# A change to a kernel

A Trainium2 kernel in raw Bass. Each change is traced through the code before it is run; then its result is given, and at the end why.

## The inputs

From the reference program:

~~~python
D_MODEL = 1024
BATCH = 1
SEQ = 256
DEPTH = 2
DEC_BATCH = 8
DEC_SEQ = 4
PAST_LEN = 1024
PAGE_SIZE = 128
HEAD_DIM = 64
MIX_W = D_MODEL
CONV_CH = MIX_W // 4
CONV_WIDTH = 31
ATTN_GROUPS = ((128, 1), (512, 4), (2048, 16))
HEADS_PER_GROUP = (MIX_W - CONV_CH) // 2 // HEAD_DIM // len(ATTN_GROUPS)
ATTN_HEADS = HEADS_PER_GROUP * len(ATTN_GROUPS)
ATTN_W = ATTN_HEADS * HEAD_DIM
ATTN_SCALE = HEAD_DIM ** -0.5
RWKV_HEADS = (MIX_W - CONV_CH - ATTN_W) // HEAD_DIM
RWKV_W = RWKV_HEADS * HEAD_DIM
LORA_DECAY = 64
LORA_AAA = 64
LORA_GATE = 128
LNX_EPS = 64e-5
ROPE_THETA = 10000.0
MEM_TOKENS = 256
XATTN_HEADS = 4
XATTN_HEAD_DIM = D_MODEL // XATTN_HEADS
D_FF = 2816
NORM_EPS = 1e-6
A_COLS = 2 * CONV_CH
B_COLS = 3 * ATTN_W
C_COLS = 3 * RWKV_W + LORA_DECAY + LORA_AAA + LORA_GATE
IN_COLS = A_COLS + B_COLS + C_COLS
F32 = jnp.float32
kernel_name = 'hymba_conv_dilated_rwkv7_macaron_step'
~~~

The reference program's inputs, by name, type and shape:

~~~text
x_prompt: float32 [1, 256, 1024]
x_sample: float32 [8, 4, 1024]
cache_conv: float32 [2, 8, 30, 256]
cache_win1_k: float32 [2, 8, 128, 2, 64]
cache_win1_v: float32 [2, 8, 128, 2, 64]
cache_win2_k: float32 [2, 8, 512, 2, 64]
cache_win2_v: float32 [2, 8, 512, 2, 64]
cache_win3_k: float32 [2, 8, 1024, 2, 64]
cache_win3_v: float32 [2, 8, 1024, 2, 64]
state_shift: float32 [2, 8, 1408]
state_wkv: float32 [2, 8, 6, 64, 64]
cache_mem_k: float32 [2, 8, 256, 4, 256]
cache_mem_v: float32 [2, 8, 256, 4, 256]
mem_prompt: float32 [1, 256, 1024]
ffn1_norm: float32 [2, 1024]
ffn1_w_gate: float32 [2, 1024, 2816]
ffn1_w_up: float32 [2, 1024, 2816]
ffn1_w_down: float32 [2, 2816, 1024]
mix_norm: float32 [2, 1024]
w_in: float32 [2, 1024, 3072]
w_out: float32 [2, 1024, 1024]
conv_w: float32 [2, 31, 256]
conv_b: float32 [2, 256]
conv_ln_g: float32 [2, 256]
conv_ln_b: float32 [2, 256]
rwkv_shift_mix: float32 [2, 1408]
rwkv_w0: float32 [2, 384]
rwkv_w_up: float32 [2, 64, 384]
rwkv_a0: float32 [2, 384]
rwkv_a_up: float32 [2, 64, 384]
rwkv_g_up: float32 [2, 128, 384]
rwkv_k_k: float32 [2, 384]
rwkv_k_a: float32 [2, 384]
rwkv_r_k: float32 [2, 6, 64]
rwkv_lnx_g: float32 [2, 384]
rwkv_lnx_b: float32 [2, 384]
xattn_norm: float32 [2, 1024]
mem_norm: float32 [2, 1024]
xattn_w_q: float32 [2, 1024, 1024]
xattn_w_kv: float32 [2, 1024, 2048]
xattn_w_o: float32 [2, 1024, 1024]
ffn2_norm: float32 [2, 1024]
ffn2_w_gate: float32 [2, 1024, 2816]
ffn2_w_up: float32 [2, 1024, 2816]
ffn2_w_down: float32 [2, 2816, 1024]
final_norm: float32 [1024]
~~~

## The kernel

This version passes the check below. Parts that the changes do not touch are left out, as marked.

~~~python
from contextlib import ExitStack
import numpy as np
import concourse.bass as bass
from concourse import mybir
F32 = mybir.dt.float32
F32R = mybir.dt.float32r
ALU = mybir.AluOpType
ACT = mybir.ActivationFunctionType
AX_X = mybir.AxisListType.X
P = 128
DEPTH, D_MODEL, D_FF = 2, 1024, 2816
TP, DEC_BATCH, DEC_SEQ = 256, 8, 4
TS = DEC_BATCH * DEC_SEQ
T = TP + TS
PAST_LEN = 1024
MEM = 256
KT = D_MODEL // P
FT = D_FF // P
HD = 64
TAPS = 31
HIST = TAPS - 1
GROUPS = ((128, 1), (512, 4), (2048, 16))
G = len(GROUPS)
CACHED = tuple(min(w, PAST_LEN) for w, _ in GROUPS)
ATTN_SCALE, X_SCALE = HD ** -0.5, 256 ** -0.5
NORM_EPS, CONV_EPS, LNX_EPS = 1e-6, 1e-5, 64e-5
HALF_DECAY = 0.5 * float(np.exp(-0.5))
NEG = -1e30
J = 3
LEVELS = (2, 4, 8, 16, 32)
HC = 2 * J * HD
CHUNKS = 7 * 32 + 8
K_BANKS = (1, 2, 3, 6, 0, 7)
V_BANKS = (6, 7, 6, 7, 0, 1, 2, 3)
LORA_AT, NORM_AT, SPREAD_AT = 11, 13, 17
SPREAD_BANKS = (4, 5, 7)
RAW = 6
IN_BANKS = tuple((n + 4) % 7 for n in range(7))
C_LO, C_G, C_K, C_R, C_V = 0, 1, 2, 5, 8
NC_TILES = 11
IN_TILES = 24
IN_SEQ = (10, 11, 12, 13, 14, 15, *range(10), *range(16, IN_TILES))
SLAB = 2048
NSLOT = 4
MEMK_EARLY = 6
K_EARLY = 4
EARLY = KT // 2
# ... lines 48 to 53 stand in the diff
          ("memk", 8), ("memv", 8), ("o", 4), ("ffn2", 33))
UNIT = SLAB // 2
NW = 3
VALUE_ORDER = (4, 5, 0, 1, 2, 3, 6, 7)
CACHES = ("wink", "winv", "memk", "memv")
ORDER = [(_name, _i) for _name, _n in STAGES for _i in range(_n)]
ORDER.remove(("out", 0))
ORDER.insert(ORDER.index(("wink", 0)), ("out", 0))
_first = ORDER.index(("in", 0))
ORDER[_first:_first + IN_TILES // 2] = [("in", _t // 2) for _t in IN_SEQ[::2]]
for _i in range(K_EARLY // 2):
    ORDER.remove(("kv", _i))
    ORDER.insert(ORDER.index(("q", 0)), ("kv", _i))
for _i in range(MEMK_EARLY):
    ORDER.remove(("memk", _i))
    ORDER.insert(ORDER.index(("kv", _i + K_EARLY // 2)) + 1, ("memk", _i))
PARKED = tuple(("memv", _i) for _i in range(4))
PARKED_BEHIND = {("kv", 4): (0, 1, 2), ("kv", 7): (3,)}
for _key in PARKED:
    ORDER.remove(_key)
NSLAB = len(ORDER)
ORDER += PARKED
SLAB_AT = {key: n for n, key in enumerate(ORDER)}
UNITS, NUNIT, UNIT_OF_SLAB = {}, 0, {}
for _n, (_name, _i) in enumerate(ORDER):
    if _name not in CACHES:
        UNITS.setdefault(_name, NUNIT)
        UNIT_OF_SLAB[_n] = NUNIT
        NUNIT += 2
def kv_unit(i):
    return UNIT_OF_SLAB[SLAB_AT["kv", i // 2]] + i % 2
SLAB_OF_UNIT = {u + half: (n, half) for n, u in UNIT_OF_SLAB.items() for half in range(2)}
RUN_ENDS = (UNITS["out"], UNITS["o"], NUNIT)
EXTRA = UNITS["out"] + NW
EXTRA_AT = 16384
ROUNDS = NSLAB // NSLOT
REST = NSLAB - ROUNDS * NSLOT
ARENA = 23910
NSTORE = 9
PAR, NPAR = {}, 0
for _name, _n in (("ffn1", 8), ("mix", 8), ("xattn", 8), ("mem", 8), ("ffn2", 8), ("final", 8), ("conv_w", 2 * TAPS),
                  ("conv_b", 2), ("conv_g", 2), ("conv_beta", 2), ("shift", NC_TILES), ("w0", J), ("a0", J),
                  ("k_k", J), ("k_a", J), ("r_k", J), ("lnx_g", J), ("lnx_b", J), ("state_shift", NC_TILES * 8),
                  ("lora", 2 * J * P)):
    PAR[_name] = NPAR
    NPAR += _n
CON, NCON = {}, 0
for _name, _n in (("ident", P), ("ones", P), ("heads", P), ("turn", P), ("cos", T), ("sin", T), ("mask", 2 * G * TP),
                  ("mask_s", G * (P + TS)), ("ident64", HD), ("level1", 2 * HD), ("levels", len(LEVELS) * HD), ("strict", P), ("upper", P),
                  ("s_masks", 6 * TS), ("s_batch", DEC_BATCH), ("scan", J * T), ("spread", P)):
    CON[_name] = NCON
    NCON += _n
def constants():
    c = np.zeros((P, NCON), np.float32)
    def put(name, a, rows=P):
        a = np.asarray(a, np.float32).reshape(rows, -1)
        c[:rows, CON[name]:CON[name] + a.shape[1]] = a
    i = np.arange(P)
    put("ident", np.eye(P))
    put("ones", np.ones((P, P)))
    put("heads", i[:, None] // HD == i[None] // HD)
    turn = np.zeros((P, P))
    for m in range(P):
        turn[m + 32 if m % HD < 32 else m - 32, m] = -1.0 if m % HD < 32 else 1.0
    put("turn", turn)
    half = HD // 2
    inv = np.power(np.float32(10000.0), -np.arange(half, dtype=np.float32) / np.float32(half)).astype(np.float32)
    pos = np.concatenate([np.arange(TP), np.tile(PAST_LEN + np.arange(DEC_SEQ), DEC_BATCH)]).astype(np.float32)
    ang = (inv[i % half][:, None] * pos[None]).astype(np.float32)
    put("cos", np.cos(ang))
    put("sin", np.sin(ang))
# ... lines 125 to 154 left out
    put("s_batch", i[:TS, None] // DEC_SEQ == np.arange(DEC_BATCH)[None], rows=TS)
# ... lines 156 to 166 left out
    def done(self, ins, name=None):
        if ins is not self.last:
            self.n += 1
            ins.then_inc(self.sem, 1)
            self.last = ins
        if name is not None and self.recording:
            assert self.at.setdefault(name, self.n) == self.n, name
        return ins
# ... lines 175 to 183 left out
    def value(self, l, name):
        return l * self.total + (self.total + (self.known.get(name, 1) if self.known else 1))
# ... lines 186 to 189 left out
def program(nc, x_in, mem_in, stream, small, consts, conv_hist, wkv_in, copies, outs, known=None):
    (y_out, conv_out, kv_out, shift_out, wkv_p_out, wkv_s_out, memk_out, memv_out) = outs
    known = known or {}
    with ExitStack() as ctx:
# ... lines 194 to 210 left out
        con = sb("con", [P, NCON])
# ... lines 212 to 219 left out
        arena = sb("arena", [P, ARENA])
        arena_at = nc.sbuf_base - ARENA * 4
        def c(name, n, rows=P, at=0):
            return con[0:rows, CON[name] + at:CON[name] + at + n]
# ... lines 224 to 302 left out
        tok = take(3, J * P)
        blocks1 = [xs[:, 0:8, :].rearrange("p c t -> p (c t)")[:, i * HC:(i + 1) * HC] for i in range(6)]
        lab, tm, xm, lo, ym, corner = zip(blocks0, blocks1)
        toks = [tok, h_free[:, J + 1:, :].rearrange("p c t -> p (c t)").rearrange("p (k c) -> p k c", k=3)]
# ... lines 307 to 313 left out
        def vsel(b):
            part, at = ((0, 0), (1, 4), (2, 7))[(b >= 4) + (b >= 7)]
            return vsel_parts[part][0:TS, b - at, :]
# ... lines 317 to 319 left out
        tok2 = take(3, J * P)
# ... lines 321 to 325 left out
        vtok = tok[:, 0:2, :].rearrange("p c (g d) -> p c g d", g=G)
        vtok_s = tok[:, 2, :].rearrange("p (g d) -> p g d", g=G)
# ... lines 328 to 349 left out
        pool_done = sem("pool_done")
# ... lines 351 to 364 left out
        TL, VL, SL, PL = (Line(s, known.get(n)) for s, n in ((tensor_done, "t"), (vector_done, "v"), (scalar_done, "s"),
                                                             (pool_done, "p")))
# ... lines 367 to 372 left out
        def _(sp):
            first, gains = CON["turn"], PAR["conv_w"]
# ... lines 375 to 381 left out
            sp.dma_start(con[:, 0:first], consts[:, 0:first]).then_inc(start_landed, 16)
            flat = stream.rearrange("l n p c -> (l n) p c")
            for l in range(DEPTH):
                for n in range(0 if l else 1, NSLAB):
# ... lines 386 to 392 left out
                    if l == 0 and n == NSLOT + 4:
                        sp.dma_start(con[:, first:], consts[:, first:]).then_inc(con_landed, 16)
# ... lines 395 to 398 left out
                        sp.wait_ge(tensor_done, TL.value(l, reader))
                        if i == 3:
                            sp.wait_ge(stored, store_value(l, "memk"))
                        sp.dma_start(parked[i], stream[l, NSLAB + i]).then_inc(parked_landed[i], 16)
                    if n % 5 == 4 and n // 5 < len(copies):
                        src, dst = copies[n // 5]
                        sp.dma_start(dst[l], src[l]).then_inc(copied, 16)
            per = KT // Y_PARTS
            for part in range(Y_PARTS):
                k = slice(part * per, (part + 1) * per)
                sp.wait_ge(vector_done, VL.value(DEPTH - 1, ("final", "h", k.stop - 1)))
                sp.dma_start(y_out[:, k], h[:, k]).then_inc(y_stored, 16)
            sp.wait_ge(copied, 16 * 6 * DEPTH)
            sp.wait_ge(y_stored, 16 * Y_PARTS)
        @block.gpsimd
        def _(pool):
            n_stores = [0]
            def store(dst, src, name):
                pool.dma_start(dst, src).then_inc(stored, 16)
                n_stores[0] += 1
                stores[name] = n_stores[0]
            def presum(l, tag, n):
                for k in range(1, n):
                    pool.wait_ge(scalar_done, SL.value(l, (tag, "sq", k)))
                    if k > 1:
                        pool.wait_ge(pool_done, PL.value(l, (tag, "added", k - 1)))
                    PL.done(nc.gpsimd.tensor_tensor(sq[:, 0, :], sq[:, 0, :], sq[:, k, :], ALU.add), (tag, "added", k))
            pool.sem_inc(pool_done, PL.total)
            nc.gpsimd.memset(hid[:, FT - 1, :], 0.0).then_inc(cleared, 1)
            for l in range(DEPTH):
                n_stores[0] = 0
                PL.begin_layer()
                presum(l, "ffn1", PRESUM["ffn1"])
                if l == 0:
                    pool.wait_ge(con_landed, 48)
                presum(l, "mix", EARLY)
                pool.wait_ge(vector_done, VL.value(l, ("ffn1", "x", KT - 1)))
                pool.wait_ge(tensor_done, TL.value(l, ("ffn1", "down", 1)))
                pool.dma_start(us4[:, :, :, 0:HIST], conv_hist[l]).then_inc(layer_landed, 16)
                pool.wait_ge(vector_done, VL.value(l, "kk_rec"))
                par = par_all[:, l, :]
                def products(tap):
                    for ch in range(2):
                        w = par[:, PAR["conv_w"] + ch * TAPS + tap:PAR["conv_w"] + ch * TAPS + tap + 1]
                        bias = par[:, PAR["conv_b"] + ch:PAR["conv_b"] + ch + 1]
                        out = (prod[:, tap % 2, ch, :] if tap else ycv[:, ch, :])[:, 0:TP]
                        if tap:
                            p_ = nc.gpsimd.tensor_scalar(out, up[:, ch, tap:tap + TP], w, None, ALU.mult)
                        else:
                            p_ = nc.gpsimd.tensor_scalar(out, up[:, ch, tap:tap + TP], w, bias, ALU.mult, ALU.add)
                        PL.done(p_)
                    PL.done(p_, ("products", tap))
                products(0)
                products(1)
                for tap in range(1, POOL_TAPS):
                    if tap + 1 < POOL_TAPS:
                        if tap > 1:
                            pool.wait_ge(pool_done, PL.value(l, ("summed", tap - 1)))
                        products(tap + 1)
                    pool.wait_ge(pool_done, PL.value(l, ("products", tap)))
                    if tap > 1:
                        pool.wait_ge(pool_done, PL.value(l, ("summed", tap - 1)))
                    PL.done(nc.gpsimd.tensor_tensor(ycv[:, :, 0:TP], ycv[:, :, 0:TP], prod[:, tap % 2, :, 0:TP], ALU.add), ("summed", tap))
                pool.wait_ge(scalar_done, SL.value(l, ("u", 1)))
                pool.dma_start(memx, mem_in).then_inc(mem_landed, 16)
                store(conv_out[l, :, :, 0:HIST], up[:, :, TP:TP + HIST], "conv_p")
                store(conv_out[l, :, :, HIST:].rearrange("p a (b t) -> p a b t", b=DEC_BATCH)[:, 0],
                      us4[:, 0, :, DEC_SEQ:], "conv_s0")
                store(conv_out[l, :, :, HIST:].rearrange("p a (b t) -> p a b t", b=DEC_BATCH)[:, 1],
                      us4[:, 1, :, DEC_SEQ:], "conv_s1")
# ... lines 469 to 474 stand in the diff
                pool.wait_ge(scalar_done, SL.value(l, ("in", IN_TILES - 1)))
                store(kv_out[l], qkv[:, G:3 * G, :], "kv")
                pool.wait_ge(vector_done, VL.value(l, ("state", 1)))
                store(wkv_p_out[l], st, "wkv_p")
                pool.wait_ge(vector_done, VL.value(l, "wkv_s"))
                store(wkv_s_out[l], wkv_s, "wkv_s")
                pool.wait_ge(vector_done, VL.value(l, ("x_out", 0)))
                pool.wait_ge(stored, store_value(l, "wkv_s"))
                PL.done(nc.gpsimd.memset(qz, 0.0), "qz_clear")
                presum(l, "xattn", PRESUM["xattn"])
                pool.wait_ge(scalar_done, SL.value(l, ("kx", KT - 1)))
                store(memk_out[l], kx, "memk")
                pool.wait_ge(scalar_done, SL.value(l, ("vx", 7)))
                pool.wait_ge(tensor_done, TL.value(l, "oxs"))
                store(memv_out[l], vx, "memv")
                presum(l, "ffn2", PRESUM["ffn2"])
            assert n_stores[0] == NSTORE
            presum(DEPTH - 1, "final", EARLY)
            pool.wait_ge(stored, 16 * NSTORE * DEPTH)
        def landed(l, n):
            s = n % NSLOT
            per = ROUNDS + (s < REST)
            return slab_landed[s], l * (16 * per) + 16 * (n // NSLOT + 1)
        def raw_unit(u):
            n, half = SLAB_OF_UNIT[u]
            return slots[:, n % NSLOT, half * UNIT:(half + 1) * UNIT]
        def next_unit(u):
            if EXTRA - NW <= u <= EXTRA:
                return u + NW + 1 if u < EXTRA else None
            return u + NW if all(not u < end <= u + NW for end in RUN_ENDS) else None
        def unit_before(u):
            return u - NW - (EXTRA < u <= EXTRA + NW)
        def w_slot(l, u):
            return (l * (NUNIT - 1) + u - (u > EXTRA)) % NW
        def w_halves(l, u):
            if u == EXTRA:
                return w_more
            return w_hi[:, w_slot(l, u), :], w_lo[:, w_slot(l, u), :]
        def next_or_own(l, tag, k):
            return (l - 1, "next") if tag == "ffn1" and k < EARLY else (l, tag)
        def ffn_banks(t):
            return ((4, 5), (6, 3))[t] if t < 2 else ((t % 2) * 2, (t % 2) * 2 + 1)
        def unit_head(u):
            return u // 2
        def sample_out(a):
            return a[:, :, TP:T].rearrange("p (h a) c -> p a h c", a=2)
        def head_columns():
            return bank[4][:, 0:2 * P].rearrange("p (a h c) -> p a h c", a=2, h=4)
        def reached(l, line, name):
            return line.sem, line.value(l, name)
        @block.tensor
        def _(pe):
            pe.sem_inc(tensor_done, TL.total)
            mm = nc.tensor.matmul
            pe.wait_ge(cleared, 1)
            for _ in range(WARM_UP):
                mm(bank[0][:, 0:64], hid[:, FT - 1, 0:P], hid[:, FT - 1, 0:64], start=True, stop=True)
            free = [None] * 8
            for l in range(DEPTH):
                TL.begin_layer()
                def claim(b, released_by):
                    if free[b] is not None:
                        pe.wait_ge(*free[b])
                    free[b] = reached(l, *released_by)
                def arrived(n):
                    if n >= NSLAB:
                        pe.wait_ge(parked_landed[n - NSLAB], 16 * l + 16)
                        return parked[n - NSLAB]
                    pe.wait_ge(*landed(l, n))
                    return slots[:, n % NSLOT, :]
# ... lines 545 to 551 left out
                def sum_squares(tag, n=T, squares=sq):
# ... lines 553 to 556 left out
                    if first > 1:
                        pe.wait_ge(pool_done, PL.value(l, (tag, "added", first - 1)))
# ... lines 559 to 653 left out
                for j in range(J):
# ... lines 655 to 657 left out
                    TL.done(mm(bank[b][:, 0:T], con[r_, CON["spread"]:CON["spread"] + P], kk_rows[r_], start=True, stop=True),
# ... lines 659 to 680 left out
                def token_rows(ct, kind, b):
                    claim(b, (SL, ("tok", ct, kind)))
# ... lines 683 to 685 left out
                    TL.done(i, ("tok", ct, kind))
                def diag_pair(ct, kind, banks):
                    for hh in range(2):
                        claim(banks[hh], (VL, ("diag", ct, 1)) if kind else (SL, ("lab", ct)))
                    for j in range(J):
                        lhs, rhs = (tile(a, j, ct) for a in pair_of[kind])
                        for e in range(2):
                            for hh in range(2):
                                own = slice(e * HD, (e + 1) * HD)
                                if kind == 0 and e == 1:
                                    o = bank[banks[hh]][own, 0:HC].rearrange("p (o c) -> p o c", o=2)[:, :, j * HD:(j + 1) * HD]
                                    r = hh_rows(rhs, hh).rearrange("p (o c) -> p o c", o=2)
                                else:
                                    o = bank[banks[hh]][own, (J + j) * HD:(J + j + 1) * HD]
                                    r = hh_rows(rhs, hh)[:, own]
                                i = mm(o, hh_rows(lhs, hh)[:, own], r, start=True, stop=True)
# ... lines 702 to 730 left out
                def right_sides(ct):
                    claim(6, (SL, ("r", ct)))
                    pe.wait_ge(scalar_done, SL.value(l, ("tok", ct, 2)))
# ... lines 734 to 754 left out
                def outputs_and_state(ct):
# ... lines 756 to 758 left out
                    pe.wait_ge(scalar_done, SL.value(l, ("tok", ct, 1)))
# ... lines 760 to 826 left out
                for kind, src in enumerate((b_p, k_p, None)):
                    claim(2 + kind, (SL, ("tok", 2, kind)))
# ... lines 829 to 831 left out
                    TL.done(i, ("tok", 2, kind))
                claim(5, (SL, ("o", 2)))
                pe.wait_ge(wkv_landed, 16 * l + 16)
                for j in range(J):
                    for b_ in range(DEC_BATCH):
                        col = TP + b_ * DEC_SEQ
                        for hh in range(2):
                            o = 2 * (j * TS + b_ * DEC_SEQ)
                            i = mm(bank[5][hh * HD:(hh + 1) * HD, o:o + 2 * DEC_SEQ].rearrange("p (q t) -> p q t", q=2),
                                   hh_rows(wkv_s[:, j, b_], hh), hh_rows(ar[:, :, j, col:col + DEC_SEQ], hh),
                                   start=j == 0 and b_ == 0, stop=False, skip_group_check=True)
                    if j == J - 1:
                        TL.done(i, "s_r0")
                    else:
                        turn(2 + j)
                def value_rows(ct):
                    n, rows = (P, slice(ct * P, (ct + 1) * P)) if ct < 2 else (TS, slice(TP, T))
                    claim(4, (SL, ("vtok", ct)))
                    for g in range(G):
                        i = nc.tensor.transpose(bank[4][0:n, g * P:(g + 1) * P], qkv[:, 2 * G + g, rows], ident)
                    TL.done(i, ("vtok", ct))
                def conv_mean(ch):
                    if ch == 0:
                        claim(2, (VL, "conv_mean"))
                        pe.wait_ge(vector_done, VL.value(l, "conv_p"))
                        pe.wait_ge(vector_done, VL.value(l, ("conv_s", 1)))
                    i = mm(bank[2][:, 0:T], ones, ycv[:, ch, :], start=ch == 0, stop=ch == 1)
                    if ch:
                        TL.done(i, ("conv", "mean"))
                value_rows(0)
                claim(0, (SL, "s_y"))
                claim(1, (VL, "s_x"))
                for hh in range(2):
                    pe.wait_ge(vector_done, VL.value(l, ("s_masked", hh)))
                for hh in range(2):
                    for j in range(J):
                        s_ = slice(j * TS, (j + 1) * TS)
                        i = mm(bank[0][0:TS, (hh * J + j) * TS:(hh * J + j + 1) * TS], sm[0:TS, hh, 1, s_], sm[0:TS, hh, 2, s_],
                               start=True, stop=True)
                TL.done(i, "s_y")
                turn(4)
                pe.wait_ge(scalar_done, SL.value(l, "s_y"))
                for hh in range(2):
                    for j in range(J):
                        s_ = slice(j * TS, (j + 1) * TS)
                        i = mm(bank[1][0:TS, (hh * J + j) * TS:(hh * J + j + 1) * TS], sm[0:TS, hh, 0, s_], sy[0:TS, hh, s_],
                               start=True, stop=True)
                TL.done(i, "s_xinc")
                value_rows(1)
                claim(6, (SL, ("r", 2)))
                pe.wait_ge(scalar_done, SL.value(l, "s_r0"))
                pe.wait_ge(scalar_done, SL.value(l, ("tok", 2, 2)))
                for j in range(J):
                    o = bank[6][0:TS, j * P:(j + 1) * P]
                    mm(o, tmp_s[:, j * TS:(j + 1) * TS], ident, start=True, stop=False, skip_group_check=True)
                    for hh in range(2):
                        i = mm(o[:, hh * HD:(hh + 1) * HD], sm[0:TS, hh, 3, j * TS:(j + 1) * TS],
                               tok2[0:TS, 2, j * P + hh * HD:j * P + (hh + 1) * HD], start=False, stop=True,
                               skip_group_check=True)
                TL.done(i, ("r", 2))
                turn(5)
                claim(7, (SL, ("u", 2)))
                pe.wait_ge(scalar_done, SL.value(l, ("r", 2)))
                pe.wait_ge(vector_done, VL.value(l, "s_x"))
                for j in range(J):
                    for hh in range(2):
                        s_ = slice(j * P + hh * HD, j * P + (hh + 1) * HD)
                        i = mm(bank[7][0:TS, s_], sm[0:TS, hh, 2, j * TS:(j + 1) * TS], rm2[0:TS, s_], start=True, stop=True)
                TL.done(i, ("u", 2))
                value_rows(2)
                pe.wait_ge(scalar_done, SL.value(l, ("u", 2)))
                for j in range(J):
                    for n in range(2):
                        for hh in range(2):
                            s_ = slice(j * P + hh * HD, j * P + (hh + 1) * HD)
                            oo = state_reads(1)[hh * HD:(hh + 1) * HD, j * DEC_BATCH:(j + 1) * DEC_BATCH]
                            i = mm(oo, tok2[0:TS, 2, s_] if n else um2[0:TS, s_],
# ... lines 909 to 917 stand in the diff
                        for hh in range(2):
                            o, s_ = bank[b][hh * HD:(hh + 1) * HD, :], slice(j * P + hh * HD, j * P + (hh + 1) * HD)
                            if n == 0:
                                mm(o, tok2[0:TS, 0, s_], usel[0:TS, :, s_], start=True, stop=False, skip_group_check=True)
                                continue
                            for part, at in zip(vsel_parts, (0, 4 * HD, 7 * HD)):
                                nb = part.shape[1]
                                i = mm(o[:, at:at + nb * HD], tok2[0:TS, 1, s_], part[0:TS, :, s_], start=False, stop=True,
                                       skip_group_check=True)
                    TL.done(i, ("s_state", j))
                def conv_variance():
                    claim(7, (SL, "conv_std"))
                    pe.wait_ge(scalar_done, SL.value(l, "conv_sq"))
                    for ch in range(2):
                        i = mm(bank[7][:, 0:T], ones, yc2[:, ch, :], start=ch == 0, stop=ch == 1)
                    TL.done(i, ("conv", "var"))
                def ln_mean():
                    for j in range(J):
                        b = (3, 5, 6)[j]
                        claim(b, (VL, ("ln_mu", j)))
                        pe.wait_ge(scalar_done, SL.value(l, ("o", 2)))
                        TL.done(mm(bank[b][:, 0:T], heads, oT[:, j, :], start=True, stop=True), ("ln_mu", j))
                def ln_variance():
                    claim(3, (SL, "ln_std"))
                    pe.wait_ge(scalar_done, SL.value(l, "ln_sq"))
                    for j in range(J):
                        i = mm(bank[3][j * 32:(j + 1) * 32, 0:T], heads[:, HD - 16:HD + 16], tmp_ln[:, j, :], start=True, stop=True)
                    TL.done(i, "ln_var")
                def ln_spread():
                    for j in range(J):
                        b = (7, 4, 5)[j]
                        claim(b, (VL, ("ln_scaled", j)))
                        pe.wait_ge(vector_done, VL.value(l, "ln_rec"))
                        r_ = slice(j * 32, (j + 1) * 32)
                        TL.done(mm(bank[b][:, 0:T], con[r_, CON["spread"]:CON["spread"] + P], ln_rows[r_], start=True, stop=True),
                                ("ln_spread", j))
                conv_mean(0)
                conv_mean(1)
                ln_mean()
                next_states(0)
                conv_variance()
                ln_variance()
                next_states(1)
                ln_spread()
                next_states(2)
                def scores(u):
                    hh, qt = divmod(u, 2)
                    n = (qt + 1) * P
                    r_ = slice(hh * HD, (hh + 1) * HD)
                    for g in range(G):
                        b = (2 * u) % 4 if qt == 0 or g < 2 else (2 * u) % 4 + 1
                        if g == 0 or (g == 2 and qt == 1):
                            claim(b, (VL, ("masked", u, int(g == 2))))
                        o = g * n if (qt == 0 or g < 2) else 0
                        i = mm(bank[b][:, o:o + n], qkv[r_, g, qt * P:(qt + 1) * P], qkv[r_, G + g, 0:n], start=True, stop=True)
                        if (qt == 1 and g == 1) or g == 2:
                            TL.done(i, ("scores", u, int(g == 2)))
                def turn_probs(u):
                    hh, qt = divmod(u, 2)
                    for kt in range(qt + 1):
                        claim(4 + kt, (SL, ("pT", u, kt)))
                        pe.wait_ge(vector_done, VL.value(l, ("probs", u)))
                        for g in range(G):
                            i = nc.tensor.transpose(bank[4 + kt][:, g * P:(g + 1) * P],
                                                    sp_[:, u % 2, g * (qt + 1) * P + kt * P:g * (qt + 1) * P + (kt + 1) * P], ident)
                        TL.done(i, ("pT", u, kt))
                def apply_probs(u):
                    hh, qt = divmod(u, 2)
                    b = 6 + hh
                    claim(b, (SL, ("attn", u)))
                    for g in range(G):
# ... lines 989 to 1100 left out
                def sample_scores(b_):
                    if b_ == 0:
                        pe.wait_ge(vector_done, VL.value(l, ("qx", KT - 1)))
                        claim(4, (SL, ("xexp", 8)))
                    w = arrived(SLAB_AT["memk", b_]).rearrange("p (d m) -> p d m", d=KT)
                    for half in range(2):
                        for hd in range(4):
                            dt = 2 * hd + half
                            i = mm(bank[4][hd * 32:(hd + 1) * 32, 0:MEM], qz[:, dt, b_ * 32:(b_ + 1) * 32], w[:, dt, :],
                                   start=b_ == 0 and half == 0, stop=b_ == DEC_BATCH - 1 and half == 1, skip_group_check=True)
                    TL.done(i, ("slab", SLAB_AT["memk", b_]))
                    if b_ == DEC_BATCH - 1:
# ... lines 1113 to 1141 left out
                for b_ in range(MEMK_EARLY, DEC_BATCH):
                    sample_scores(b_)
# ... lines 1144 to 1165 left out
                def sample_values(batches):
                    for b_ in batches:
                        if b_ == VALUE_ORDER[0]:
                            claim(5, (SL, "oxs"))
                            pe.wait_ge(scalar_done, SL.value(l, ("xpT", 8)))
                        w = arrived(SLAB_AT["memv", b_]).rearrange("p (k c) -> p k c", k=2)
                        for kt in range(2):
                            for hd in range(4):
                                i = mm(bank[5][hd * 32:(hd + 1) * 32, 0:256], pz[:, kt, b_ * P + hd * 32:b_ * P + (hd + 1) * 32],
                                       w[:, kt, hd * 256:(hd + 1) * 256], start=b_ == VALUE_ORDER[0] and kt == 0,
                                       stop=b_ == VALUE_ORDER[-1] and kt == 1, skip_group_check=True)
                        TL.done(i, ("slab", SLAB_AT["memv", b_]))
# ... lines 1178 to 1203 left out
            pe.wait_ge(pool_done, PL.value(l, ("final", "added", EARLY - 1)))
# ... lines 1205 to 1210 left out
        def _(act):
# ... lines 1212 to 1220 left out
            def next_layer(l):
                at = min(l + 1, DEPTH - 1)
                def unit(u):
                    if l == DEPTH - 1:
                        copy(idle[:, u:u + 1], con[:, CON["ones"]:CON["ones"] + 1], ("next", "hi_w", u))
# ... lines 1226 to 1245 left out
            for l in range(DEPTH):
# ... lines 1247 to 1258 left out
                def root(tag, rs_, n):
                    SL.done(fn(warm, con[:, CON["ones"]:CON["ones"] + 1], ACT.Sqrt))
# ... lines 1261 to 1382 left out
                def token_rows(ct, kind, b):
                    act.wait_ge(tensor_done, TL.value(l, ("tok", ct, kind)))
                    copy(toks[ct][:, kind], bank[b][:, 0:J * P], ("tok", ct, kind))
                for ct in range(2):
                    b = 4 * ct + 2
                    act.wait_ge(vector_done, VL.value(l, ("diag", ct, 0)))
                    copy(lab[ct].rearrange("p (h c) -> p h c", h=2), banks8[:, b:b + 2, HC // 2:HC])
                    copy(corner[ct][HD:P].rearrange("p (h c) -> p h c", h=2), banks8[HD:P, b:b + 2, 0:HC // 2], ("lab", ct))
                def level_y(ct, m):
                    r_ = slice(0, P) if m < len(LEVELS) else slice(0, HD)
                    act.wait_ge(tensor_done, TL.value(l, ("y", ct, m)))
                    copy(ym[ct][r_], bank[4 * ct][r_, 0:HC], ("y", ct, m))
                def heads6(a):
                    return a.rearrange("p (h c) -> p h c", h=2 * J)
                def own_blocks(ct):
                    act.wait_ge(vector_done, VL.value(l, ("x", ct, len(LEVELS) - 1)))
                    for e in range(2):
                        own = slice(e * HD, (e + 1) * HD)
                        copy(xfull[ct][own, :, own], heads6(xm[ct])[own])
                def last_block(ct):
                    act.wait_ge(tensor_done, TL.value(l, ("xinc", ct, len(LEVELS))))
                    copy(xfull[ct][0:HD, :, HD:P], heads6(bank[4 * ct + 1][0:HD, 0:HC]), ("xfull", ct))
                def right_sides(ct):
                    act.wait_ge(tensor_done, TL.value(l, ("r", ct)))
                    copy(rm, bank[6][:, 0:J * P], ("r", ct))
                def solved(ct):
                    act.wait_ge(tensor_done, TL.value(l, ("u", ct)))
                    copy(um, bank[7][:, 0:J * P], ("u", ct))
                def outputs(ct):
                    act.wait_ge(tensor_done, TL.value(l, ("o_state", ct)))
                    copy(oT[:, :, ct * P:(ct + 1) * P], bank[4][:, 0:J * P].rearrange("p (j t) -> p j t", j=J), ("o", ct))
                for m in range(len(LEVELS)):
                    level_y(0, m)
                    level_y(1, m)
                    if m == 3:
                        token_rows(0, 2, 2)
                        token_rows(0, 0, 3)
                    elif m == 4:
                        token_rows(0, 1, 2)
                level_y(0, len(LEVELS))
                act.wait_ge(vector_done, VL.value(l, "zeroed"))
                own_blocks(0)
                level_y(1, len(LEVELS))
                last_block(0)
                right_sides(0)
                own_blocks(1)
                last_block(1)
                solved(0)
                token_rows(1, 2, 0)
                outputs(0)
                token_rows(1, 0, 7)
                token_rows(1, 1, 2)
                right_sides(1)
                solved(1)
                outputs(1)
                for kind in range(3):
                    act.wait_ge(tensor_done, TL.value(l, ("tok", 2, kind)))
                    copy(tok2[0:TS, kind], bank[2 + kind][0:TS, 0:J * P], ("tok", 2, kind))
                act.wait_ge(tensor_done, TL.value(l, "s_r0"))
                copy(tmp_s.rearrange("p (g t) -> p g t", t=DEC_SEQ), state_reads(0), "s_r0")
                def value_rows(ct):
                    act.wait_ge(tensor_done, TL.value(l, ("vtok", ct)))
                    if ct < 2:
                        copy(vtok[:, ct], bank[4][:, 0:G * P].rearrange("p (g c) -> p g c", g=G), ("vtok", ct))
                    else:
                        copy(vtok_s[0:TS], bank[4][0:TS, 0:G * P].rearrange("p (g c) -> p g c", g=G), ("vtok", ct))
                value_rows(0)
                act.wait_ge(tensor_done, TL.value(l, "s_y"))
                copy(sy[0:TS], bank[0][0:TS, 0:2 * J * TS].rearrange("p (h c) -> p h c", h=2), "s_y")
                def select(name, dst, src, batches):
                    for b_ in batches:
# ... lines 1454 to 1474 stand in the diff
                act.wait_ge(vector_done, VL.value(l, ("ln_mu", J - 1)))
                SL.done(fn(tmp_ln, oT, ACT.Square), "ln_sq")
                act.wait_ge(tensor_done, TL.value(l, ("conv", "var")))
                SL.done(fn(yc2[:, 0, :], bank[7][:, 0:T], ACT.Sqrt, bias=CONV_EPS, scale=1.0 / 256), "conv_std")
                act.wait_ge(tensor_done, TL.value(l, "ln_var"))
                SL.done(fn(ln_rows, bank[3][0:J * 32, 0:T], ACT.Sqrt, bias=LNX_EPS, scale=1.0 / HD), "ln_std")
                act.wait_ge(vector_done, VL.value(l, "conv_norm"))
                for ch in range(2):
                    SL.done(fn(yc2[:, ch, :], ycv[:, ch, :], ACT.Tanh, scale=0.5, bias=half_beta[:, ch:ch + 1]),
                            "conv_tanh" if ch else None)
                def probs(u):
                    qt = u % 2
                    n = G * (qt + 1) * P
                    act.wait_ge(vector_done, VL.value(l, ("nmax", u)))
                    SL.done(fn(sp_[:, qt, 0:n], sp_[:, qt, 0:n], ACT.Exp, scale=ATTN_SCALE, bias=astat[:, 1, u:u + 1],
                               accum_out=astat[:, 2, u:u + 1]), ("exp", u))
                def turned(u):
                    for kt in range(u % 2 + 1):
                        act.wait_ge(tensor_done, TL.value(l, ("pT", u, kt)))
                        copy(spT[:, u % 2, :, kt, :], bank[4 + kt][:, 0:G * P].rearrange("p (g c) -> p g c", g=G), ("pT", u, kt))
                def attended(u):
                    hh, qt = divmod(u, 2)
                    act.wait_ge(tensor_done, TL.value(l, ("attn", u)))
                    r_ = slice(hh * HD, (hh + 1) * HD)
                    copy(h[r_, 2:2 + G, qt * P:(qt + 1) * P], bank[6 + hh][r_, 0:G * P].rearrange("p (g c) -> p g c", g=G),
                         ("attn", u))
                def memory_squares(tiles):
                    for k in tiles:
                        square("mem", memx, MEM, k, hm)
                probs(0)
                probs(1)
                turned(0)
                act.wait_ge(vector_done, VL.value(l, "rwkv_out"))
                copy(h_hi[:, 0:2, :], h[:, 0:2, :])
                copy(h_hi[:, 5:5 + J, :], h[:, 5:5 + J, :], "mix_hi")
                attended(0)
                probs(2)
                turned(1)
                act.wait_ge(mem_landed, 16 * l + 16)
                memory_squares(range(2))
                attended(1)
                memory_squares(range(2, 4))
                probs(3)
                memory_squares(range(4, 6))
                turned(2)
                memory_squares(range(6, KT))
                attended(2)
                turned(3)
                act.wait_ge(vector_done, VL.value(l, ("nmax", 4)))
                SL.done(fn(ss[0:64], ss[0:64], ACT.Exp, scale=ATTN_SCALE, bias=astat[0:64, 1, 4:5],
                           accum_out=astat[0:64, 2, 4:5]), ("exp", 4))
                attended(3)
                act.wait_ge(tensor_done, TL.value(l, "psn"))
                copy(psn[0:TS], bank[4][0:TS, 0:G * 64].rearrange("p (g c) -> p g c", g=G), "psn")
                act.wait_ge(vector_done, VL.value(l, "p_clear"))
                ps = bank[3][:, 0:G * 64].rearrange("p (g e d h t) -> p g e d h t", g=G, e=2, d=4, h=2)
                copy(p_own[:, :, :, 0:8], bank[3][:, 0:64].rearrange("p (e d c) -> p e d c", e=2, d=4))
                for hh in range(2):
                    copy(p_own[:, :, :, 32 + 4 * hh:32 + 4 * hh + 100:33], ps[:, 1, :, :, hh])
                    for t2 in range(2):
                        o = 160 + 4 * hh + 34 * t2
                        copy(p_own[:, :, :, o:o + 2], ps[:, 2, :, :, hh, 2 * t2:2 * t2 + 2], "psT" if (hh, t2) == (1, 1) else None)
                act.wait_ge(scalar_done, SL.value(l, ("attn", 3)))
                copy(h_hi[:, 2:2 + G, 0:TP], h[:, 2:2 + G, 0:TP], "attn_hi_p")
                def memory_hi(tiles):
                    for k in tiles:
                        act.wait_ge(vector_done, VL.value(l, ("mem", "h", k)))
                        copy(hm_hi[:, k, :], hm[:, k, :], ("mem", "h_hi", k))
                root("mem", mem_rs, MEM)
                memory_hi(range(2))
                act.wait_ge(tensor_done, TL.value(l, "s_out"))
# ... lines 1546 to 1644 left out
        def _(dve):
# ... lines 1646 to 1672 left out
            for l in range(DEPTH):
# ... lines 1674 to 1769 left out
                def shifted(t):
                    dve.wait_ge(scalar_done, SL.value(l, ("in", t)))
                    D(stt(xs[:, t, 0:TP], f_p[:, t, 0:TP], pr("shift", t), xs[:, t, 0:TP], ALU.mult, ALU.add))
                    own = bt(xs[:, t, TP:T])
                    D(stt(own, f_s[:, t, :, 0:DEC_SEQ], pr("shift", t), own, ALU.mult, ALU.add), ("xs", t))
# ... lines 1775 to 1800 left out
                def conv_samples(ch):
# ... lines 1802 to 1806 left out
                    own = ycv[:, ch, TP:T]
                    D(nc.vector.tensor_reduce(own, conv_s[ch].rearrange("p b t k -> p (b t) k"), AX_X, ALU.add))
                    settle()
                    D(ts(own, own, pr("conv_b", ch), None, ALU.add), ("conv_s", ch))
# ... lines 1811 to 1941 left out
                def taps(first, stop):
                    for tap in range(first, stop):
                        settle()
                        for ch in range(2):
                            src = up[:, ch, tap:tap + TP]
                            if tap == POOL_TAPS:
# ... lines 1948 to 1965 left out
                taps(POOL_TAPS, POOL_TAPS + 2)
# ... lines 1967 to 1969 left out
                taps(POOL_TAPS + 2, POOL_TAPS + 4)
# ... lines 1971 to 1973 left out
                def own(g, hh):
                    return qkv[hh * HD:(hh + 1) * HD, g, TP:T].rearrange("p (d e t) -> p e d t", e=2, t=DEC_SEQ)
                def query_rows():
                    dve.wait_ge(pool_done, PL.value(l, "q_clear"))
                    q6 = qbd.rearrange("p g (e d h t) -> p g e d h t", e=2, d=4, h=2)
                    for hh in range(2):
                        r_ = slice(hh * HD, (hh + 1) * HD)
                        for g in range(G):
                            D(cp(q6[r_, g, :, :, hh], own(g, hh)))
                        D(cp(q_own[r_, :, :, 4 * hh:4 * hh + 4], own(0, hh)))
                        D(cp(q_own[r_, :, :, 32 + 4 * hh:32 + 4 * hh + 100:33], own(1, hh)))
                        for t2 in range(2):
                            o = 160 + 4 * hh + 34 * t2
                            D(cp(q_own[r_, :, :, o:o + 2], own(2, hh)[:, :, :, 2 * t2:2 * t2 + 2]),
# ... lines 1988 to 2005 left out
                taps(POOL_TAPS + 4, TAPS)
                settle()
                dve.wait_ge(pool_done, PL.value(l, ("summed", POOL_TAPS - 1)))
# ... lines 2009 to 2118 left out
                for t in range(KT):
# ... lines 2120 to 2123 left out
                    if t == 0:
                        dve.wait_ge(pool_done, PL.value(l, "qz_clear"))
# ... lines 2126 to 2181 left out
        return {"t": (TL.at, TL.per_layer()), "v": (VL.at, VL.per_layer()), "s": (SL.at, SL.per_layer()),
                "p": (PL.at, PL.per_layer()), "stores": stores}
# ... lines 2184 to 2252 left out
def build(nc, arrays, known):
# ... lines 2254 to 2256 left out
    for g in (1, 2, 3):
        for n in "kv":
            size = (CACHED[g - 1] - DEC_SEQ) * P
            dst = nc.dram_tensor(f"out_win{g}{n}", (DEPTH, DEC_BATCH, size), F32, kind="ExternalOutput").ap()
# ... lines 2261 to 2301 left out
~~~

## The check

Each version is built for the chip and then run in the instruction-level simulator with its race detector on. The run must end, and the outputs must be finite and agree with the reference within bounds. A version can fail by a data race, a semaphore race, a deadlock, NaN or inf, wrong values, a read of memory that it has not written, or a refusal by the build. The simulator fills memory that was never written with NaN and refuses most reads of bytes that still belong to an earlier tile.

## Change 1, to the kernel above

~~~diff
--- before.py
+++ after.py
@@ -48,6 +48,7 @@
 PRESUM = {"ffn1": KT - 1, "mix": EARLY, "xattn": KT - 1, "ffn2": KT - 1}
 EARLY_UNITS = 2
 POOL_TAPS = 23
+POOL_SELECTS = 4
 WARM_UP = 12
 Y_PARTS = 4
 STAGES = (("ffn1", 33), ("in", 12), ("wink", 4), ("winv", 4), ("out", 4), ("q", 4), ("kv", 8),
@@ -469,6 +470,11 @@
                 pool.wait_ge(tensor_done, TL.value(l, "s_r0"))
                 PL.done(nc.gpsimd.memset(q_rows, 0.0))
                 PL.done(nc.gpsimd.memset(qbd, 0.0), "q_clear")
+                pool.wait_ge(scalar_done, SL.value(l, ("tok", 2, 2)))
+                pool.wait_ge(pool_done, PL.value(l, ("summed", POOL_TAPS - 1)))
+                for b_ in range(POOL_SELECTS, DEC_BATCH):
+                    own = con[0:TS, CON["s_batch"] + b_:CON["s_batch"] + b_ + 1]
+                    PL.done(nc.gpsimd.tensor_scalar(vsel(b_), tok2[0:TS, 2, :], own, None, ALU.mult), ("v_sel", b_))
                 pool.wait_ge(vector_done, VL.value(l, "shift_out"))
                 store(shift_out[l], shift_o, "shift")
                 pool.wait_ge(vector_done, VL.value(l, "roped"))
@@ -909,9 +915,8 @@
                                    bt(sm[0:TS, hh, 4 + n, j * TS:(j + 1) * TS]), start=False, stop=n == 1, skip_group_check=True)
                 TL.done(i, "s_o")
                 def next_states(j):
-                    for n in "vu":
-                        pe.wait_ge(scalar_done, SL.value(l, (n + "_sel", DEC_BATCH - 1)))
-                    pe.wait_ge(scalar_done, SL.value(l, ("v_sel", 6)))
+                    pe.wait_ge(scalar_done, SL.value(l, ("u_sel", DEC_BATCH - 1)))
+                    pe.wait_ge(pool_done, PL.value(l, ("v_sel", DEC_BATCH - 1)))
                     b = (0, 1, 2)[j]
                     claim(b, (VL, ("s_state", j)))
                     for n in range(2):
@@ -1454,21 +1459,19 @@
                         own = con[0:TS, CON["s_batch"] + b_:CON["s_batch"] + b_ + 1]
                         SL.done(fn(dst(b_), src, ACT.Copy, scale=own), (name, b_))
                 act.wait_ge(scalar_done, SL.value(l, ("tok", 2, 2)))
-                select("v_sel", vsel, tok2[0:TS, 2, :], range(4))
+                select("v_sel", vsel, tok2[0:TS, 2, :], range(2))
                 act.wait_ge(tensor_done, TL.value(l, ("r", 2)))
                 copy(rm2[0:TS], bank[6][0:TS, 0:J * P], ("r", 2))
                 value_rows(1)
-                select("v_sel", vsel, tok2[0:TS, 2, :], range(7, DEC_BATCH))
                 act.wait_ge(tensor_done, TL.value(l, ("u", 2)))
                 copy(um2[0:TS], bank[7][0:TS, 0:J * P], ("u", 2))
+                select("v_sel", vsel, tok2[0:TS, 2, :], range(2, POOL_SELECTS))
                 act.wait_ge(scalar_done, SL.value(l, ("u", 2)))
                 select("u_sel", lambda b_: usel[0:TS, b_, :], um2[0:TS], range(2))
                 act.wait_ge(tensor_done, TL.value(l, "s_o"))
                 for j in range(J):
                     copy(bt(oT[:, j, TP:T]), state_reads(1)[:, j * DEC_BATCH:(j + 1) * DEC_BATCH], ("o", 2) if j == J - 1 else None)
                 value_rows(2)
-                act.wait_ge(pool_done, PL.value(l, ("summed", POOL_TAPS - 1)))
-                select("v_sel", vsel, tok2[0:TS, 2, :], range(4, 7))
                 select("u_sel", lambda b_: usel[0:TS, b_, :], um2[0:TS], range(2, DEC_BATCH))
                 act.wait_ge(vector_done, VL.value(l, "conv_mean"))
                 SL.done(fn(yc2, ycv, ACT.Square), "conv_sq")
~~~

### Trace

1. The hunks in order.
 - New constant `POOL_SELECTS = 4`.
 - Pool stream, after `"q_clear"`: two waits (`scalar_done` at `("tok", 2, 2)`, `pool_done` at `("summed", POOL_TAPS - 1)`), then four `tensor_scalar` products into `vsel(4)` to `vsel(7)`, counted on `pool_done`.
 - PE `next_states`: the scalar waits on `v_sel` 7 and 6 become one pool wait on `v_sel` 7; the wait on `u_sel` 7 stays.
 - Activation stream: `v_sel` 0..1 stay first, 2..3 move behind the `um2` copy, 4..7 go, and so does the wait on `summed`.

2. Which bytes do the four Pool trips write? `vsel` picks `((0, 0), (1, 4), (2, 7))[(b >= 4) + (b >= 7)]`. For b=4 the sum is 1: part 1, index 0. For b=6 it is part 1, index 2. For b=7 the sum is 2: part 2, index 0. Each write covers rows 0:32 and J*P = 384 columns. Activation writes b=0,1 and then 2,3, all in part 0, so all eight selections are made exactly once.

3. Are the operands legal? `tok2[0:TS, 2, :]` is 32 x 384 in SBUF, the target is the same shape in the SBUF parts, and `own` is a 32 x 1 column of `con`. GpSimd touches no PSUM here. The form matches the convolution's `tensor_scalar(out, ..., w, None, ALU.mult)`. The product is what ACT Copy with `scale=own` gave: a row times 0 or 1. Legality and values close.

4. Has `con` arrived? `s_batch` comes after `turn` in the table, so it belongs to `con[:, first:]`, which increments `con_landed`. Pool has `pool.wait_ge(con_landed, 48)` at l=0, long before. This read closes.

5. Is `tok2[:, 2]` written first? Activation runs kinds 0, 1, 2 of `copy(tok2[0:TS, kind], bank[2 + kind]..., ("tok", 2, kind))`, and the new Pool wait names kind 2. Its `SL` name exists. The read is ordered after the copy.

6. Part 1 had a reason to wait: the old Activation lines waited on `summed` at tap 22 before selecting 4..6. The two-tap product buffer shows slices `[:, tap % 2, ch, :]` cut to 0:TP; if its full rows are T = 288 long, it holds 2*2*288 = 1152 columns, exactly 3*384. So part 1 plausibly lies on `prod`. Trace: tap 1 adds `prod[:, 1]`; a middle tap 11 writes product 12 after `summed` 10; tap 22 adds `prod[:, 0]` and marks `("summed", 22)`. The Trainium skill's GPSIMD page warns that consecutive Pool instructions are no barrier between Q7 cores. The new line `pool.wait_ge(pool_done, PL.value(l, ("summed", POOL_TAPS - 1)))` supplies the semaphore wait, so part 1 closes against Pool's own reads.

7. Part 2, b=7. Previously Activation wrote it after `("r", 2)` and `("vtok", 1)` had come from PE. Pool has now waited only for `s_r0`, `("tok", 2, 2)` and `summed`. Could the bytes be in use by something that PE reads between `s_r0` and `("r", 2)`? The visible reads there are `qkv`, `sm`, `sy`, `tmp_s`, `tok2` and the constant `ident`. `tmp_s` holds 3*32 = 96 columns and `tok2` is itself the source; neither is a natural 384-column home. The old place between two PE waits also looks like filler for an idle Activation slot. The definition of `vsel_parts` is left out, so this ordering is neither proved nor broken by a printed line.

8. Do the four Pool writes conflict with one another? They go to four distinct 384-column rows. Source and scalar are read-only. No wait among them is needed.

9. Does PE see everything? `next_states(0)` waits for `u_sel` 7 on Activation. That is the last selection there, so the value of `scalar_done` includes `v_sel` 0..3 before it. The pool wait at `v_sel` 7 counts the increments of 4, 5, 6 as well. PE then reads `part[0:TS, :, s_]` for all three parts. Read after write closes for every batch.

10. Counters: `PL.done` adds one per distinct instruction, and each name `("v_sel", 4..7)` is marked once per layer. `SL` keeps names for 0..3 only; the visible waits on `SL` for 6 and 7 are gone. Layer totals come from the recorded run, so the four extra increments shift later Pool values consistently. No printed wait uses a literal `pool_done` value.

11. Could there be a cycle? Pool at `v_sel` waits for Activation's `("tok", 2, 2)`, which needs PE's transposes before `s_r0`; Pool had already waited for `s_r0`. `summed` is earlier on Pool itself. PE's `next_states` waits for Pool, and Pool's stretch from `q_clear` to `v_sel` waits for nothing PE issues after `next_states`. DVE's `query_rows` needs `q_clear`, which precedes the new waits. Later waits on `shift_out` and `roped` come after `v_sel` and do not hold it. No cycle appears.

12. Did removing Activation's `summed` wait expose anything? It also preceded `u_sel` 2..7, the Square of `ycv` and later writes. The Square waits for vector `conv_mean`; PE's mean waits for `conv_p`, and DVE waits for `("summed", POOL_TAPS - 1)` before its final combination. That chain remains. `usel` would need to lie on a Pool buffer to suffer: `up` is stored and tapped later, `ycv` stays live, and `prod` plausibly holds part 1, which PE reads together with `usel`, so likely none of them is it.

13. Write after read of `tok2[:, 2]`: Pool is a new reader. Any writer ordered behind `s_state` is behind `v_sel` 7 through PE. In layer 1 the copy into `tok2` follows layer 0's `next_states` on PE by its tensor wait. Reuse of that arena by lines left out cannot be examined. Likewise Pool's layer-1 writes to the parts follow layer-1 `s_r0`, which PE completes after layer-0 `s_state`: the tensor-engine page says matmuls complete in program order.

14. Moving `v_sel` 2..3 behind the `um2` copy keeps writer and engine; both still precede `u_sel` 7. Nothing breaks.

15. Weighing: values, operands, counts, visible producers and progress close. The riskiest new access is Pool's earlier write of `vsel(7)`, whose home is unseen; for part 1 the explicit `summed` wait closes it. For PE's reads of parts 1 and 2, the `pool_done` wait at `v_sel` 7 closes them. If anything fails, a data race on part 2 or on reused `tok2` would be first. The forecast is a pass, with that reserve.

Verdict before the run: it passes the check (chance of passing: 70 in 100).

### Result

The version passed the check. It also gave the right result on a Trainium2 chip.

## Why change 1 passed

A near version failed with a data race:

~~~text
RaceCondition: Single-core race (core 0)
WRITE(arena) without proper synchronization with prior op READ(arena) which is Pool instruction #84, but this WRITE is only synchronized with Pool instructions through #83.
Prior Instruction I-751 :  PL TensorTensor wait:S[pool_done]>=172 out=[dt.float32@arena_set+22182:[[23910, 128], [288, 2], [1, 256]]] in=[dt.float32@arena_set+22182:[[23910, 128], [288, 2], [1, 256]], dt.float32@arena_set+22758:[[23910, 128], [288, 2], [1, 256]]] op=AluOpType.add  update:S[pool_done]++1
[cut]
~~~

From that version to this one:

~~~diff
--- before.py
+++ after.py
@@ -472,4 +472,5 @@
                 PL.done(nc.gpsimd.memset(qbd, 0.0), "q_clear")
                 pool.wait_ge(scalar_done, SL.value(l, ("tok", 2, 2)))
+                pool.wait_ge(pool_done, PL.value(l, ("summed", POOL_TAPS - 1)))
                 for b_ in range(POOL_SELECTS, DEC_BATCH):
                     own = con[0:TS, CON["s_batch"] + b_:CON["s_batch"] + b_ + 1]
~~~

The riskiest new write is the Pool selection into `vsel(4)` to `vsel(6)`. The old Activation selections of those batches stood behind `act.wait_ge(pool_done, PL.value(l, ("summed", POOL_TAPS - 1)))`, which the change removes. The same wait now stands on Pool, before the loop.

The near version lacks only that line. Its message names as prior read a Pool add whose second input starts at arena column 22758; the first, `ycv`, starts at 22182, and 22182 + 576 = 22758. From there to `ARENA` = 23910 are 1152 columns, which is 2 * 2 * 288 for `prod` and also 3 * 384 for three selections. Column 22758 would then be `prod[:, 0]`, used by even taps, so the add is likely that of tap 22. The writer is cut off; likely it is the first new `tensor_scalar`. Its write was synchronized with Pool only through #83, and the add is #84.

The deciding rule is in the message: the race detector does not count Pool program order as synchronization between two Pool instructions, so a semaphore wait or an explicit drain is needed. The Trainium skill's GPSIMD page, which step 6 cites, warns of partitions that a different core wrote. Here the add starts at partition 0 and the selections are written as `[0:TS]`, so rows 0:32 likely belong to the same cores in both, and the message alone carries the point. With the added wait, the add completes first. On the consumer side, `pe.wait_ge(pool_done, PL.value(l, ("v_sel", DEC_BATCH - 1)))` orders the matmul reads.

The trace in hindsight. Step 6 decided it: the overlap of part 1 with `prod`, guessed from sizes, and the wait on `summed`. The message's 22758 to 23910 agrees with its 1152 columns.

Step 7 is false in "Pool has now waited only for": Pool had also waited for `"kk_rec"`, `("u", 1)` and others. Its "neither is a natural 384-column home" is false for `tok2`, which is `take(3, J * P)`, three rows of 384 columns.

Steps 7 and 13 rested on left-out homes of the selection parts and the arena, and step 12 guessed where `usel` lies. The pass, in the simulator and on the chip, showed no fault from the `vsel(7)` and `tok2` doubts.

To carry over. When work guarded by a wait on another engine's progress moves onto that engine, keep the wait: on Pool, the last reader of the reused buffer standing earlier in the same stream does not order the new write.
